# A change to a kernel

A Trainium2 kernel in raw Bass. Each change is traced through the code before it is run; then its result is given, and at the end why.

## The inputs

From the reference program:

~~~python
D_MODEL = 1024
BATCH = 1
SEQ = 2048
DEPTH = 1
GRID_W = 64
CTX_LEN = 256
DN_HEADS = 4
DN_HEAD_DIM = 128
DN_WIDTH = DN_HEADS * DN_HEAD_DIM
DN_CHUNK = 64
DN_CONV_W = 3
HY_WIDTH = 256
HY_BANDS = 16
HY_EMB = 1 + 2 * HY_BANDS
HY_ORDER = 64
HY_CONV_W = 3
HY_TARGET = 1e-2
HY_FAST = 0.3
HY_SLOW = 1.5
SC_WIDTH = 256
SC_CONV_W = 3
N_BRANCH = 3
A_COLS = 4 * DN_WIDTH + 4 * DN_HEADS
B_OFF = A_COLS
C_OFF = B_OFF + 3 * HY_WIDTH
G_OFF = C_OFF + 3 * SC_WIDTH
N_IN = G_OFF + N_BRANCH * D_MODEL
N_EXPERTS = 16
CAPACITY_FACTOR = 2
EXPERT_FF = 768
NORM_EPS = 1e-6
kernel_name = "hybrid_deltanet_hyena_shortconv_ecmoe_diffusion"
~~~

The reference program's inputs, by name, type and shape:

~~~text
x: float32 [1, 2048, 1024]
c: float32 [1, 1024]
ctx: float32 [1, 256, 1024]
c_ctx: float32 [1024]
ada_w: float32 [1, 1024, 6144]
ada_b: float32 [1, 6144]
norm1_g: float32 [1, 1024]
norm2_g: float32 [1, 1024]
w_in: float32 [1, 1024, 6672]
dn_conv_w: float32 [1, 3, 1536]
dn_a_log: float32 [1, 2, 4]
dn_dt_bias: float32 [1, 2, 4]
dn_norm_g: float32 [1, 128]
hy_conv_w: float32 [1, 3, 768]
hy_conv_b: float32 [1, 768]
hy_w1: float32 [1, 33, 64]
hy_b1: float32 [1, 64]
hy_w2: float32 [1, 64, 64]
hy_b2: float32 [1, 64]
hy_w3: float32 [1, 64, 512]
hy_freq: float32 [1, 64]
hy_d_bias: float32 [1, 256]
sc_conv_w: float32 [1, 3, 256]
w_branch_a: float32 [1, 512, 1024]
w_branch_b: float32 [1, 256, 1024]
w_branch_c: float32 [1, 256, 1024]
w_out: float32 [1, 1024, 1024]
router_w: float32 [1, 1024, 16]
exp_w_gate: float32 [1, 16, 1024, 768]
exp_w_up: float32 [1, 16, 1024, 768]
exp_w_down: float32 [1, 16, 768, 1024]
final_norm_g: float32 [1024]
~~~

## The kernel

This version passes the check below. Parts that the changes do not touch are left out, as marked.

~~~python
import math
from contextlib import ExitStack
import numpy as np
import concourse.bass as bass
from concourse import mybir
F32 = mybir.dt.float32
U32 = mybir.dt.uint32
ALU = mybir.AluOpType
ACT = mybir.ActivationFunctionType
AXX = mybir.AxisListType.X
ds = bass.ds
P = 128
D = 1024
KD = D // P
SEQ, CTX = 2048, 256
TOK = CTX + SEQ
TW = 512
NT = SEQ // TW
GRID_W = 64
HEADS, HD = 4, 128
DNW = HEADS * HD
A_COLS = 4 * DNW + 4 * HEADS
HW = 256
B_OFF = A_COLS
C_OFF = B_OFF + 3 * HW
G_OFF = C_OFF + 3 * HW
# ... lines 27 to 38 left out
R_HYW, R_HYB, R_SCW, R_HYD, R_DNW, R_MLP = 41, 59, 65, 71, 73, 109
N_ROWS = 112
# ... lines 41 to 44 left out
    ui, li, su, sl = r <= c, r >= c, r < c, r > c
# ... lines 46 to 95 left out
def build(nc, A, out, stop=99):
    scr = lambda name, shape: nc.dram_tensor(name, shape, F32).ap()
# ... lines 98 to 100 left out
    z_d, y_d = scr("z_d", (SEQ, HW)), scr("y_d", (SEQ, HW))
# ... lines 102 to 107 left out
    with ExitStack() as top:
        used = []
        def sem(name):
            used.append(nc.alloc_semaphore(name))
            return used[-1]
# ... lines 113 to 116 left out
        def sbt(stack, name, shape, dt=F32):
            return stack.enter_context(nc.sbuf_tensor(name, shape, dt))
        PS = [top.enter_context(nc.psum_tensor(f"bank{i}", [P, 512], F32)) for i in range(8)]
        settled = top.enter_context(nc.semaphore("settled"))
        def plainly(eng):
            eng.sem_inc(settled, 1)
        eye = sbt(top, "eye", [P, P])
        ones = sbt(top, "ones", [P, P])
        epst = sbt(top, "epst", [P, 1])
        cols = sbt(top, "cols", [P, N_ROWS])
# ... lines 127 to 129 left out
        PH = top.enter_context(ExitStack())
        hT = sbt(PH, "hT", [P, KD, SEQ])
        gst = top.enter_context(ExitStack())
        hTc = sbt(gst, "hTc", [P, KD, CTX])
        def h_of(k, off, n):
            return hTc[:, k, off:off + n] if off < CTX else hT[:, k, off - CTX:off - CTX + n]
# ... lines 136 to 163 left out
                def _(sp):
                    sp.dma_start(eye[:, :], A["t_eye"]).then_inc(rows_in, 16)
                    for b in range(4):
                        sp.dma_start(ada[:, b], A["ada_w"][0, :, b * 512:(b + 1) * 512].rearrange("(k p) c -> p k c", p=P)).then_inc(ada_in[b], 16)
                    sp.dma_start(cb[:, :, :], A["ctx"][0].rearrange("(j p) c -> p j c", p=P)).then_inc(x_in[0], 16)
                    for g in range(1, 5):
                        sp.wait_ge(ada_mm, g)
                        sp.dma_start(rows_of(g), A["x"][0, (g - 1) * TW:g * TW, :].rearrange("(j p) c -> p j c", p=P)).then_inc(x_in[g], 16)
# ... lines 172 to 431 left out
        toff = lambda n: 0 if n == 0 else CTX + (n - 1) * TW
# ... lines 433 to 439 left out
        with ExitStack() as st:
            TB, YB, SB, NTB = 3, 7, 4, 3
# ... lines 442 to 470 left out
            with nc.Block() as block:
# ... lines 472 to 568 left out
                def _(act):
# ... lines 570 to 602 left out
                    def to_nat(g):
                        r, w = turn_no[g], width(units[g][2])
                        act.wait_ge(tr_mm, r + 1)
                        if r >= NTB:
                            act.wait_ge(nat_st[r % NTB], nat_stored(r - NTB))
                        act.activation(nat[:, r % NTB, 0:w], PS[6 + r % 2][:, 0:w], ACT.Copy).then_inc(nat_ok, 1)
# ... lines 609 to 631 left out
                def _(dve):
# ... lines 633 to 655 left out
                    def normed(g):
                        q, w = norm_no[g], width(units[g][2])
                        scale = HD ** -0.5 if units[g][1] == 0 else 1.0
# ... lines 659 to 672 left out
                    def mod_out(b):
# ... lines 674 to 676 left out
                        dst = modb[:, b // 2, b % 2 * 512:(b % 2 + 1) * 512]
# ... lines 678 to 705 left out
                def _(sp):
                    sp.dma_start(wg[:, :, :], A["w_in"][0, :, 4 * DNW:A_COLS].rearrange("(k p) c -> p k c", p=P)).then_inc(gw_in, 16)
                    sp.dma_start(dtb[:, :], A["dn_dt_bias"].rearrange("a d h -> a (d h)").to_broadcast([P, 8])).then_inc(gw_in, 16)
                    sp.dma_start(alog[:, :], A["dn_a_log"].rearrange("a d h -> a (d h)").to_broadcast([P, 8])).then_inc(gw_in, 16)
                    sp.dma_start(tri[:, :, :], A["t_tri"]).then_inc(gw_in, 16)
# ... lines 711 to 781 left out
        with ExitStack() as st:
# ... lines 783 to 788 left out
            S, R, V, O = big("S", 2), big("R", 2), big("V", 2), big("O", 4)
# ... lines 790 to 801 left out
            def mixed(v, b, h, n, first):
                at = v[:, first, h, :]
                step = (1 - 2 * first) * HEADS * P + b
# ... lines 805 to 814 left out
            def turned(it, e, l, x):
                return it * (4 * (NL - 1)) + (e // 2 * (2 * (NL - 1)) + 2 * (l - 1) + x + 1)
# ... lines 817 to 828 left out
            with nc.Block() as block:
                @block.sync
                def _(sp):
# ... lines 832 to 842 left out
                    def step(it, w, inverse, more):
# ... lines 844 to 858 left out
                def _(pe):
# ... lines 860 to 925 left out
                    def step(it, w, inverse, more):
# ... lines 927 to 956 left out
                def _(act):
# ... lines 958 to 981 left out
                    def step(it, w, inverse, more):
# ... lines 983 to 986 left out
                def _(pool):
# ... lines 988 to 1012 left out
                    def step(it, w, inverse, more):
# ... lines 1014 to 1032 left out
                def _(dve):
# ... lines 1034 to 1047 left out
                    def base(it, e):
# ... lines 1049 to 1059 left out
                    def merges(it, e):
                        for l in range(NL):
# ... lines 1062 to 1066 left out
                            for x in halves:
                                dve.wait_ge(U_mm, merge(it, e, l, x))
                                t = mixed(T, b, 2 * x, 2, 0)
                                dve.tensor_tensor(t, t, PS[2 + x][:, 0:2 * P].rearrange("p (n t b) -> p n t b", t=2, b=b), ALU.subtract).then_inc(up_ok, 1)
# ... lines 1071 to 1074 left out
                    def step(it, w, inverse, more):
# ... lines 1076 to 1087 left out
                        if inverse:
                            base(it, nx)
                            attention(it, nx)
                        for e in es:
# ... lines 1092 to 1094 left out
                            dve.tensor_tensor(S[:, d], S[:, d], b4(5 + 2 * d), ALU.add).then_inc(s_ok, 1)
                            dve.wait_ge(o1_ok, item(it, e))
                            dve.tensor_tensor(O[:, e], O[:, e], b4(4 + 2 * d), ALU.add).then_inc(o_ok, 1)
                        if inverse:
                            merges(it, nx)
                    all_steps(dve, step)
        if stop == 5:
            return
        gst.close()
        recycle()
# ... lines 1105 to 1243 stand in the diff
        with ExitStack() as st:
            zb = sbt(st, "zb", [P, 2, HW])
            hb = sbt(st, "hb", [P, 2, 2 * HW])
            fw = sbt(st, "fw", [P, 2, NB, 2 * FK])
            az = sbt(st, "az", [2 * FK, 2, 3, NB, HW])
            b_in, b_free, a_mm, a_ev, a_st = [sem("b_in0"), sem("b_in1")], sem("b_free"), sem("a_mm"), sem("a_ev"), [sem("a_st0"), sem("a_st1")]
            NBLK = FN // NB
            LD = 16 * (2 * NB + 1)
            with nc.Block() as block:
                @block.sync
                def _(sp):
                    with sp.Fori(0, NBLK // 2) as i:
                        for b in range(2):
                            sp.wait_ge(b_free, i * 2 + b + 1)
                            for buf, src in ((zb, z_d), (hb, h_d)):
                                for n in range(NB):
                                    sp.dma_start(buf[n * FR:(n + 1) * FR, b], src.rearrange("(a n) c -> n a c", n=FN)[ds(i * 2 * NB + (b * NB + n), 1)]
                                                 .rearrange("n a c -> (n a) c")).then_inc(b_in[b], 16)
                            sp.dma_start(fw[:, b], A["t_fa"][:, ds(i * 2 + b, 1)].rearrange("p a n k -> p (a n) k")).then_inc(b_in[b], 16)
                @block.tensor
                def _(pe):
                    with pe.Fori(0, NBLK // 2) as i:
# ... lines 1266 to 1308 left out
        with ExitStack() as st:
# ... lines 1310 to 1316 left out
            with nc.Block() as block:
# ... lines 1318 to 1360 left out
                def _(act):
# ... lines 1362 to 1377 left out
                    dst = fb_d.rearrange("r n k c -> (r n) (k c)")
# ... lines 1379 to 1394 left out
                def _(pool):
                    def body(n, b, k):
                        for v in range(2):
                            pool.wait_ge(sp_pr, n * 4 + v * 2 + 5)
                            pool.tensor_tensor(yp[:, v, 0, :], yp[:, v, 0, :], yp[:, v, 1, :], ALU.add).then_inc(sp_y, 1)
                    blocks(pool, body)
        if stop == 9:
            return
        with ExitStack() as st:
# ... lines 1404 to 1408 left out
            with nc.Block() as block:
# ... lines 1410 to 1434 left out
                def _(dve):
# ... lines 1436 to 1441 left out
                    with dve.Fori(0, NBLK // 2) as i:
# ... lines 1443 to 1448 left out
                def _(act):
                    with act.Fori(0, NBLK // 2) as i:
                        for b in range(2):
                            act.wait_ge(d_ev, i * NB + b * (NB // 2) + NB // 2 + 4)
                            act.dma_start(y_d.rearrange("(a n) c -> a n c", n=FN)[:, ds(i * 2 * NB + b * NB, NB), :], ys[:, b]).then_inc(d_st[b], 16)
                    for b in range(2):
                        act.wait_ge(d_st[b], 16 * (NBLK // 2 + 1))
        if stop == 10:
# ... lines 1457 to 1462 stand in the diff
            yn, ty = sbt(st, "yn", [P, 2, 4, HW]), sbt(st, "ty", [P, 2, TW])
            o_in, o_free, sum_ok, osq_ok, oss_ok = [sem("o_in0"), sem("o_in1")], sem("o_free"), sem("sum_ok"), sem("osq_ok"), sem("oss_ok")
            oln, ort, on_ok, o_tr, ya_ok = sem("oln"), sem("ort"), sem("on_ok"), sem("o_tr"), sem("ya_ok")
            y_in, y_free, y_tr, y_ok1, y_ok2 = [sem("y_in0"), sem("y_in1")], sem("y_free"), sem("y_tr"), sem("y_ok1"), sem("y_ok2")
            with nc.Block() as block:
                @block.sync
                def _(sp):
                    with sp.Fori(0, 2) as i:
                        for b in range(2):
                            sp.wait_ge(y_free, i * 2 + b + 1)
                            sp.dma_start(yn[:, b], y_d[ds(i * 1024 + b * TW, TW), :].rearrange("(j p) c -> p j c", p=P)).then_inc(y_in[b], 16)
                    with sp.Fori(0, TILES // 2) as i:
                        for b in range(2):
                            sp.wait_ge(o_free, i * 2 + b + 1)
                            for buf, src, lead in ((ofb, o_d[0], CTX // P), (obb, o_d[1], CTX // P), (szb, sz_d, 0)):
                                sp.dma_start(buf[:, b], src[ds(i * 2 + (b + lead), 1)].rearrange("a p h t -> p (a h) t")).then_inc(o_in[b], 16)
                @block.gpsimd
                def _(pool):
                    with pool.Fori(0, 2) as i:
                        for b in range(2):
                            for h in range(2):
                                pool.wait_ge(y_ok1, i * 4 + b * 2 + h + 3)
                                plainly(pool)
                                v = x0T[:, h, ds(i * 1024 + b * TW, TW)]
                                pool.tensor_tensor(v, v, ty[:, h, :], ALU.mult).then_inc(y_ok2, 1)
                    with pool.Fori(0, TILES // 2) as i:
                        for b in range(2):
                            pool.wait_ge(o_in[b], i * 48 + 48)
                            pool.tensor_tensor(ofb[:, b], ofb[:, b], obb[:, b], ALU.add).then_inc(sum_ok, 1)
# ... lines 1492 to 1504 left out
                def _(dve):
# ... lines 1506 to 1508 left out
                    with dve.Fori(0, 2) as i:
                        for b in range(2):
                            for h in range(2):
                                dve.wait_ge(y_tr, i * 4 + b * 2 + h + 1)
                                dve.wait_ge(y_ok2, i * 4 + b * 2 + h + 1)
                                dve.scalar_tensor_tensor(ty[:, h, :], zT[:, h, ds(i * 1024 + b * TW, TW)], cols[:, R_HYD + h:R_HYD + h + 1],
                                                         PS[4 + h][:, :], ALU.mult, ALU.add).then_inc(y_ok1, 1)
                    with dve.Fori(0, TILES // 2) as i:
                        for b in range(2):
# ... lines 1518 to 1521 left out
                            dve.tensor_tensor(ofb[:, b], ofb[:, b], ss[:, b, :].unsqueeze(2).to_broadcast([P, HEADS, P]), ALU.mult).then_inc(on_ok, 1)
                            dve.wait_ge(o_tr, at)
                            dve.scalar_tensor_tensor(yaT[:, :, ds(i * 2 * P + b * P, P)], PS[b][:, :].rearrange("p (h t) -> p h t", t=P),
                                                     cols[:, R_NG:R_NG + 1], szb[:, b], ALU.mult, ALU.mult).then_inc(ya_ok, 1)
# ... lines 1526 to 1528 left out
                def _(pe):
                    pe.sem_inc(y_ok2, 2)
                    with pe.Fori(0, 2) as i:
                        for b in range(2):
                            pe.wait_ge(y_in[b], i * 16 + 16)
                            for h in range(2):
                                pe.wait_ge(y_ok1, i * 4 + b * 2 + h + 1)
                                for j in range(4):
                                    last = pe.transpose(PS[4 + h][:, j * P:(j + 1) * P], yn[:, b, j, h * P:(h + 1) * P], eye[:, :])
                                last.then_inc(y_tr, 1)
                            pe.wait_ge(y_tr, i * 4 + b * 2 + 2)
                            pe.sem_inc(y_free, 1)
                    with pe.Fori(0, TILES // 2) as i:
                        for b in range(2):
                            pe.wait_ge(on_ok, i * 2 + b + 1)
                            for h in range(HEADS):
                                last = pe.transpose(PS[b][:, h * P:(h + 1) * P], ofb[:, b, h, :], eye[:, :])
                            last.then_inc(o_tr, 1)
        if stop == 11:
# ... lines 1548 to 1554 stand in the diff
            raw_in, bw_in, mg_st = [sem("raw_in0"), sem("raw_in1")], [sem(f"bw_in{j}") for j in range(3)], [sem(f"mg_st{i}") for i in range(4)]
            p1_mm, p5_mm, c11_mm, u2_mm, c12_mm, u3_mm, c21_mm, o_mm = [sem(n) for n in ("p1_mm", "p5_mm", "c11_mm", "u2_mm", "c12_mm", "u3_mm", "c21_mm", "o_mm")]
            s1_ok, s2_ok, s3_ok, s4_ok = [sem(n) for n in ("s1_ok", "s2_ok", "s3_ok", "s4_ok")]
            t1_ok, t2_ok, t3_ok, t4_ok = [sem(n) for n in ("t1_ok", "t2_ok", "t3_ok", "t4_ok")]
            p1s_ok, p5s_ok, u2s_ok, c11_ok, c12_ok, c22_ok = [sem(n) for n in ("p1s_ok", "p5s_ok", "u2s_ok", "c11_ok", "c12_ok", "c22_ok")]
            sg_ok, pr_ok, add_ok = [[sem(f"{n}{i}") for i in range(4)] for n in ("sg_ok", "pr_ok", "add_ok")]
            quads = [(p, cp, j) for p in range(2) for cp in range(KD // 2) for j in range(3)]
            NQ = len(quads)
            QP = NQ // 2
            places = [(0, 0), (0, 1), (1, 1), (1, 0)]
            branch = [(yaT, 0, 4, "w_branch_a"), (x0T, 4, 2, "w_branch_b"), (ycT, 6, 2, "w_branch_c")]
            def w(q, r, c):
                return raw[:, q % 2, 4 * c:4 * c + 4, r * P:(r + 1) * P]
            def t(p, r, c):
                return hT[:, 4 * r:4 * r + 4, (2 * p + c) * TW:(2 * p + c + 1) * TW]
            X, Y, Z = [lambda q, b=b: PS[b + 3 * (q % 2)] for b in range(3)]
            O = lambda q, i: PS[6 + i % 2]
            sums = lambda q: sum(1 for v in quads[:q] if v[2] > 0)
            with nc.Block() as block:
                @block.sync
                def _(sp):
                    def load_raw(q):
                        _, cp, j = quads[q]
                        c0 = G_OFF + j * D + cp * 2 * P
                        sp.dma_start(raw[:, q % 2], A["w_in"][0, :, c0:c0 + 2 * P].rearrange("(k p) c -> p k c", p=P)).then_inc(raw_in[q % 2], 16)
# ... lines 1580 to 1602 left out
                def _(pe):
                    def product(bank, lhs, rhs, first):
                        for k in range(4):
                            mm = pe.matmul(bank[:, :], lhs[:, k, :], rhs[:, k, :], start=first and k == 0, stop=k == 3, skip_group_check=not first)
                        return mm
                    def branch_product(q, i):
                        p, cp, j = quads[q]
                        src, k0, nk, _ = branch[j]
# ... lines 1611 to 1615 left out
                        for k in range(nk):
                            mm = pe.matmul(O(q, i)[:, :], bw[:, k0 + k, r * P:(r + 1) * P], src[:, k, (2 * p + c) * TW:(2 * p + c + 1) * TW],
# ... lines 1618 to 1658 left out
                def _(act):
                    def kept(dst, bank, mm, ok, q):
                        act.wait_ge(mm, q + 1)
                        act.activation(dst[:, :], bank[:, :], ACT.Copy).then_inc(ok, 1)
# ... lines 1663 to 1683 left out
                def _(dve):
                    def gated(q, i):
                        dve.wait_ge(o_mm, 4 * q + i + 1)
                        dve.wait_ge(sg_ok[i], q + 1)
                        if quads[q][2] == 0:
                            if q >= 3:
                                dve.wait_ge(mg_st[i], 16 * (q // 3))
                            dst = mg[:, i, :]
                        else:
                            dst = sg[:, i, :]
                        dve.tensor_tensor(dst, sg[:, i, :], O(q, i)[:, :], ALU.mult).then_inc(pr_ok[i], 1)
                    def summed(q, i, bank, mm, other, other_ok, ok):
# ... lines 1696 to 1702 left out
                    def s1(q):
                        dve.wait_ge(raw_in[q % 2], 16 * (q // 2 + 1))
                        if q >= 1:
                            dve.wait_ge(p5_mm, q)
                        dve.tensor_tensor(S1[:, :, :], w(q, 1, 0), w(q, 1, 1), ALU.add).then_inc(s1_ok, 1)
                    def s2(q):
                        dve.wait_ge(s1_ok, q + 1)
                        if q >= 1:
                            dve.wait_ge(u2_mm, q)
                        dve.tensor_tensor(S2[:, :, :], S1[:, :, :], w(q, 0, 0), ALU.subtract).then_inc(s2_ok, 1)
                    def s3(q):
                        dve.wait_ge(s1_ok, q + 1)
                        dve.tensor_tensor(w(q, 1, 0), w(q, 0, 0), w(q, 1, 0), ALU.subtract).then_inc(s3_ok, 1)
                    def s4(q):
                        dve.wait_ge(s2_ok, q + 1)
                        if q >= 1:
                            dve.wait_ge(c12_mm, q)
                        dve.tensor_tensor(S4[:, :, :], w(q, 0, 1), S2[:, :, :], ALU.subtract).then_inc(s4_ok, 1)
                    def t1(p):
                        dve.wait_ge(p5_mm, QP * p)
                        dve.tensor_tensor(T1[:, :, :], t(p, 0, 1), t(p, 0, 0), ALU.subtract).then_inc(t1_ok, 1)
                    def t2(p):
                        dve.wait_ge(t1_ok, p + 1)
                        dve.wait_ge(u2_mm, QP * p)
                        dve.tensor_tensor(T2[:, :, :], t(p, 1, 1), T1[:, :, :], ALU.subtract).then_inc(t2_ok, 1)
                    def t3(p):
                        dve.wait_ge(t1_ok, p + 1)
                        dve.tensor_tensor(t(p, 0, 1), t(p, 1, 1), t(p, 0, 1), ALU.subtract).then_inc(t3_ok, 1)
                    def t4(p):
                        dve.wait_ge(t2_ok, p + 1)
                        dve.wait_ge(c21_mm, QP * p)
                        dve.tensor_tensor(T4[:, :, :], t(p, 1, 0), T2[:, :, :], ALU.subtract).then_inc(t4_ok, 1)
# ... lines 1735 to 1740 left out
                    for q in range(NQ + 1):
                        turn = q == QP - 1
# ... lines 1743 to 1774 left out
                def _(pool):
                    for q in range(NQ):
                        if quads[q][2] == 0:
                            continue
                        for i in range(4):
                            pool.wait_ge(pr_ok[i], q + 1)
                            pool.tensor_tensor(mg[:, i, :], mg[:, i, :], sg[:, i, :], ALU.add).then_inc(add_ok[i], 1)
# ... lines 1782 to 1791 left out
        with ExitStack() as st:
            XB, HB = 3, 3
# ... lines 1794 to 1797 left out
            s1 = sbt(st, "s1", [P, XB, 1])
# ... lines 1799 to 1803 left out
            with nc.Block() as block:
# ... lines 1805 to 1836 left out
                def _(pe):
# ... lines 1838 to 1842 left out
                    def turn(t):
                        pe.wait_ge(h2_ok, t + 1)
                        if t >= 1:
                            pe.wait_ge(h2_cp, t)
                        for k in range(KD):
                            last = pe.transpose(PS[4 + k // 4][:, k % 4 * P:(k % 4 + 1) * P], h2[:, t % HB, k * P:(k + 1) * P], eye[:, :])
                        last.then_inc(h2_tr, 1)
# ... lines 1850 to 2140 left out
                    def turn(i, b, at):
                        pe.wait_ge(xe_in[b], i * 32 + 32)
                        for k2 in range(KD // 2):
                            for k in (2 * k2, 2 * k2 + 1):
                                for j in range(2):
                                    last = pe.transpose(PS[k2][:, (k % 2 * 2 + j) * P:(k % 2 * 2 + j + 1) * P], xe[:, b, j, k * P:(k + 1) * P], eye[:, :])
                            last.then_inc(xe_tr, 1)
# ... lines 2148 to 2216 left out
                def _(sp):
                    for t in range(TILES):
                        sp.dma_start(x1b[:, t, :], x1_d[t * P:(t + 1) * P, :]).then_inc(n_in[t], 16)
                    for t in range(TILES):
                        sp.wait_ge(n_ok, t + 1)
                        sp.dma_start(out[0, t * P:(t + 1) * P, :], x1b[:, t, :]).then_inc(n_st, 16)
                    sp.wait_ge(n_st, 16 * TILES)
                @block.vector
                def _(dve):
                    for t in range(TILES):
                        dve.wait_ge(n_rt, t + 1)
                        dve.scalar_tensor_tensor(x1b[:, t, :], x1b[:, t, :], sf[:, t, :], fgb[:, :], ALU.mult, ALU.mult).then_inc(n_ok, 1)
# ... lines 2229 to 2254 left out
    A = {n: nc.dram_tensor(f"in_{n}", a.shape, F32, kind="ExternalInput").ap() for n, a in given.items()}
# ... lines 2256 to 2259 left out
~~~

## The check

Each version is built for the chip and then run in the instruction-level simulator with its race detector on. The run must end, and the outputs must be finite and agree with the reference within bounds. A version can fail by a data race, a semaphore race, a deadlock, NaN or inf, wrong values, a read of memory that it has not written, or a refusal by the build. The simulator fills memory that was never written with NaN and refuses most reads of bytes that still belong to an earlier tile.

## Change 1, to the kernel above

~~~diff
--- before.py
+++ after.py
@@ -1105,139 +1105,283 @@
         yst = top.enter_context(ExitStack())
         x0T = sbt(yst, "x0T", [P, 2, SEQ])
         ycT = sbt(yst, "ycT", [P, 2, SEQ])
-        yaT = sbt(yst, "yaT", [P, HEADS, SEQ])
-        zT = yaT[:, 0:2, :]
+        zT = sbt(yst, "zT", [P, 2, SEQ])
         with ExitStack() as st:
-            wh = sbt(st, "wh", [P, 6, KD, P])
-            x1s, cs = sbt(st, "x1s", [P, SEQ]), sbt(st, "cs", [P, SEQ])
-            tmp, tm2 = sbt(st, "tmp_h", [P, 2, TW]), sbt(st, "tm2", [P, TW])
-            nat = sbt(st, "nat_h", [P, 2, TW])
-            NH2 = 24
-            w_ok, w_free = [sem(f"wh_ok{k}") for k in range(6)], sem("wh_free")
-            mm_ok, ps_free, c1, c2, c3 = sem("mm_ok_h"), sem("ps_free_h"), sem("c1_h"), sem("c2_h"), sem("c3_h")
-            z_ok, z_tr, znat_ok, z_st, ch_ok, yc_ok, zc_ok = sem("z_ok"), sem("z_tr"), sem("znat_ok"), [sem("z_st0"), sem("z_st1")], sem("ch_ok"), sem("yc_ok"), sem("zc_ok")
-            kinds = [(kind, n) for kind in range(6) for n in range(NT)]
+            raw, S1, S2, S4 = sbt(st, "raw_h", [P, 2, KD, 2 * P]), *[sbt(st, n, [P, 4, P]) for n in ("S1_h", "S2_h", "S4_h")]
+            T1, T2, T3, T4 = [sbt(st, n, [P, 4, TW]) for n in ("T1_h", "T2_h", "T3_h", "T4_h")]
+            p1s, p5s, u2s = [sbt(st, n, [P, TW]) for n in ("p1s_h", "p5s_h", "u2s_h")]
+            cb, cs = sbt(st, "cb_h", [P, 3, TW]), sbt(st, "cs", [P, 4, TW])
+            tmp, tm2, nat = [sbt(st, n, [P, 2, TW]) for n in ("tmp_h", "tm2", "nat_h")]
+            raw_in, z_st = [sem("raw_in0_h"), sem("raw_in1_h")], [sem("z_st0"), sem("z_st1")]
+            p1_mm, p5_mm, c11_mm, u2_mm, c12_mm, u3_mm, c21_mm = [sem(n + "_h") for n in ("p1_mm", "p5_mm", "c11_mm", "u2_mm", "c12_mm", "u3_mm", "c21_mm")]
+            s1_ok, s2_ok, s3_ok, s4_ok, t1_ok, t2_ok, t3_ok, t4_ok = [sem(n + "_h") for n in ("s1_ok", "s2_ok", "s3_ok", "s4_ok", "t1_ok", "t2_ok", "t3_ok", "t4_ok")]
+            p1s_ok, p5s_ok, u2s_ok, c11_ok, c12_ok, c22_ok, x_free = [sem(n + "_h") for n in ("p1s_ok", "p5s_ok", "u2s_ok", "c11_ok", "c12_ok", "c22_ok", "x_free")]
+            prod_ok, mid_ok, tap_ok, post_ok, z_tr, znat_ok = [sem(n + "_h") for n in ("prod_ok", "mid_ok", "tap_ok", "post_ok", "z_tr", "znat_ok")]
+            quads = [(p, kind) for p in range(2) for kind in range(6)]
+            NQ, QP = 12, 6
+            places = [(0, 0), (0, 1), (1, 1), (1, 0)]
+            conv_kinds = (0, 1, 2, 5)
+            convs = lambda q, i: sum(4 for v in quads[:q] if v[1] in conv_kinds) + i + 1
+            prods = lambda q, i: 4 * quads[q][0] + i + 1
+            turned = lambda p, i: 4 * p + i + 1
+            def w(q, r, c):
+                return raw[:, q % 2, 4 * c:4 * c + 4, r * P:(r + 1) * P]
+            def t(p, r, c):
+                return hT[:, 4 * r:4 * r + 4, (2 * p + c) * TW:(2 * p + c + 1) * TW]
+            X, Y, Z = lambda q: PS[q % 2], PS[2], PS[3]
+            def at(v, q, i):
+                h, c = places[i]
+                return v[:, h, (2 * quads[q][0] + c) * TW:(2 * quads[q][0] + c + 1) * TW]
+            def summand(q, i):
+                kind = quads[q][1]
+                if kind == 3:
+                    return at(ycT, q, i)
+                if kind == 4:
+                    return cs[:, i, :]
+                return X(q)[:, :] if i == 3 else cb[:, i, :]
             with nc.Block() as block:
                 @block.sync
                 def _(sp):
-                    with sp.Fori(0, 2) as h:
-                        for kind in range(6):
-                            sp.wait_ge(w_free, h * 6 + kind + 1)
-                            sp.dma_start(wh[:, kind, :, :], A["w_in"][0, :, ds(h * P + (B_OFF + kind * HW), P)]
-                                         .rearrange("(k p) c -> p k c", p=P)).then_inc(w_ok[kind], 16)
+                    def load_raw(q):
+                        c0 = B_OFF + quads[q][1] * HW
+                        sp.dma_start(raw[:, q % 2], A["w_in"][0, :, c0:c0 + HW].rearrange("(k p) c -> p k c", p=P)).then_inc(raw_in[q % 2], 16)
+                    load_raw(0)
+                    load_raw(1)
+                    for q in range(1, NQ + 1):
+                        p, kind = quads[q - 1]
+                        if q + 1 < NQ:
+                            sp.wait_ge(c21_mm, q)
+                            load_raw(q + 1)
+                        if kind == 3:
+                            for i, (h, c) in enumerate(places):
+                                sp.wait_ge(znat_ok, turned(p, i))
+                                sp.dma_start(z_d[(2 * p + c) * TW:(2 * p + c + 1) * TW, h * P:(h + 1) * P].rearrange("(j p) c -> p j c", p=P),
+                                             nat[:, i % 2, :].rearrange("p (j c) -> p j c", c=P)).then_inc(z_st[i % 2], 16)
+                    for b in range(2):
+                        sp.wait_ge(z_st[b], 64)
                 @block.tensor
                 def _(pe):
-                    def turn(h, n):
-                        pe.wait_ge(z_ok, h * NT + n + 1)
-                        pe.wait_ge(znat_ok, h * NT + n + 1)
+                    def product(bank, lhs, rhs, first):
+                        for k in range(4):
+                            mm = pe.matmul(bank[:, :], lhs[:, k, :], rhs[:, k, :], start=first and k == 0, stop=k == 3, skip_group_check=not first)
+                        return mm
+                    def turn(q, i):
+                        p = quads[q][0]
+                        pe.wait_ge(post_ok, convs(q - 1, i))
+                        if turned(p, i) > 2:
+                            pe.wait_ge(znat_ok, turned(p, i) - 2)
                         for j in range(4):
-                            last = pe.transpose(PS[4 + n % 2][:, j * P:(j + 1) * P], tmp[:, n % 2, j * P:(j + 1) * P], eye[:, :])
+                            last = pe.transpose(PS[4 + i % 2][:, j * P:(j + 1) * P], at(zT, q, i)[:, j * P:(j + 1) * P], eye[:, :])
                         last.then_inc(z_tr, 1)
-                    with pe.Fori(0, 2) as h:
-                        for u, (kind, n) in enumerate(kinds):
-                            if n == 0:
-                                pe.wait_ge(w_ok[kind], h * 16 + 16)
-                            pe.wait_ge(ps_free, h * NH2 + u + 1)
-                            for k in range(KD):
-                                last = pe.matmul(PS[u % 4][:, :], wh[:, kind, k, :], h_of(k, toff(n + 1), TW),
-                                                 start=(k == 0), stop=(k == KD - 1))
-                            last.then_inc(mm_ok, 1)
-                            if n == NT - 1:
-                                pe.wait_ge(mm_ok, h * NH2 + u + 1)
-                                pe.sem_inc(w_free, 1)
-                            if 9 <= u < 13:
-                                turn(h, u - 9)
+                    for q in range(NQ):
+                        p, kind = quads[q]
+                        pe.wait_ge(raw_in[q % 2], 16 * (q // 2 + 1))
+                        if q >= 2:
+                            pe.wait_ge(x_free, q - 1)
+                        product(X(q), w(q, 0, 0), t(p, 0, 0), True).then_inc(p1_mm, 1)
+                        pe.wait_ge(s1_ok, q + 1)
+                        pe.wait_ge(t1_ok, p + 1)
+                        if q >= 1:
+                            pe.wait_ge(c12_ok, q)
+                        product(Z, S1, T1, True).then_inc(p5_mm, 1)
+                        if q >= 1:
+                            pe.wait_ge(c11_ok, q)
+                        product(Y, w(q, 0, 1), t(p, 1, 0), True).then_inc(c11_mm, 1)
+                        if kind == 3:
+                            turn(q, 0)
+                        pe.wait_ge(s2_ok, q + 1)
+                        pe.wait_ge(t2_ok, p + 1)
+                        pe.wait_ge(p1s_ok, q + 1)
+                        product(X(q), S2, T2, False).then_inc(u2_mm, 1)
+                        if kind == 3:
+                            turn(q, 1)
+                        pe.wait_ge(s4_ok, q + 1)
+                        pe.wait_ge(p5s_ok, q + 1)
+                        product(Z, S4, t(p, 1, 1), False).then_inc(c12_mm, 1)
+                        if kind == 3:
+                            turn(q, 2)
+                        pe.wait_ge(s3_ok, q + 1)
+                        pe.wait_ge(t3_ok, p + 1)
+                        pe.wait_ge(u2s_ok, q + 1)
+                        product(X(q), w(q, 1, 0), T3, False).then_inc(u3_mm, 1)
+                        if kind == 3:
+                            turn(q, 3)
+                        pe.wait_ge(t4_ok, p + 1)
+                        pe.wait_ge(c22_ok, q + 1)
+                        product(X(q), w(q, 1, 1), T4, False).then_inc(c21_mm, 1)
                 @block.scalar
                 def _(act):
-                    act.sem_inc(znat_ok, 2)
-                    for b in range(2):
-                        act.sem_inc(z_st[b], 16)
-                    with act.Fori(0, 2) as h:
-                        for u, (kind, n) in enumerate(kinds):
-                            sl = slice(n * TW, (n + 1) * TW)
-                            if kind == 5:
-                                act.wait_ge(ch_ok, h * NT + n + 1)
-                                act.wait_ge(yc_ok, h * NT + n + 1)
-                                plainly(act)
-                                act.activation(tm2[:, :], tmp[:, n % 2, :], ACT.Copy,
-                                               scale=cols[:, ds(h + (R_SCW + 2), 1)]).then_inc(c1, 1)
-                                continue
-                            act.wait_ge(mm_ok, h * NH2 + u + 1)
-                            plainly(act)
-                            src = PS[u % 4][:, :]
-                            if kind < 3:
-                                if kind == 2:
-                                    act.wait_ge(zc_ok, h * NT + n + 1)
-                                    act.wait_ge(z_tr, h * NT + n) if n else None
-                                    plainly(act)
-                                dst = (x0T[:, ds(h, 1), sl].rearrange("p a t -> p (a t)"), x1s[:, sl], tmp[:, n % 2, :])[kind]
-                                act.activation(dst, src, ACT.Identity, bias=cols[:, ds(h + (R_HYB + kind * 2), 1)],
-                                               scale=cols[:, ds(h + (R_HYW + 6 + kind * 2), 1)]).then_inc(c1, 1)
-                            elif kind == 3:
-                                act.activation(ycT[:, ds(h, 1), sl].rearrange("p a t -> p (a t)"), src, ACT.Copy).then_inc(c1, 1)
-                            else:
-                                act.activation(cs[:, sl], src, ACT.Copy).then_inc(c1, 1)
-                            if 10 <= u < 14:
-                                m = u - 10
-                                act.wait_ge(z_tr, h * NT + m + 1)
-                                act.wait_ge(z_st[m % 2], h * 32 + (m // 2) * 16 + 16)
-                                act.activation(nat[:, m % 2, :], PS[4 + m % 2][:, :], ACT.Copy).then_inc(znat_ok, 1)
-                                act.wait_ge(znat_ok, h * NT + m + 3)
-                                act.dma_start(z_d[m * TW:(m + 1) * TW, ds(h * P, P)].rearrange("(j p) c -> p j c", p=P),
-                                              nat[:, m % 2, :].rearrange("p (j c) -> p j c", c=P)).then_inc(z_st[m % 2], 16)
-                    for b in range(2):
-                        act.wait_ge(z_st[b], 80)
-                @block.gpsimd
-                def _(pool):
-                    pool.sem_inc(zc_ok, 2)
-                    with pool.Fori(0, 2) as h:
-                        for n in range(NT):
-                            pool.wait_ge(z_ok, h * NT + n + 1)
-                            plainly(pool)
-                            pool.tensor_copy(zT[:, ds(h, 1), n * TW:(n + 1) * TW].rearrange("p a t -> p (a t)"),
-                                             tmp[:, n % 2, :]).then_inc(zc_ok, 1)
+                    def kept(dst, bank, mm, used, ok, q):
+                        act.wait_ge(mm, q + 1)
+                        if q >= 1:
+                            act.wait_ge(used, q)
+                        act.activation(dst[:, :], bank[:, :], ACT.Copy).then_inc(ok, 1)
+                    def middle(q, i):
+                        p, kind = quads[q]
+                        h, c = places[i]
+                        if kind not in conv_kinds:
+                            return
+                        if kind == 5:
+                            act.wait_ge(prod_ok, prods(q, i))
+                            if convs(q, i) > 2:
+                                act.wait_ge(post_ok, convs(q, i) - 2)
+                            act.activation(tm2[:, i % 2, :], tmp[:, i % 2, :], ACT.Copy, scale=cols[:, R_SCW + 2 + h:R_SCW + 3 + h]).then_inc(mid_ok, 1)
+                            return
+                        act.wait_ge((c11_ok, c12_ok, c22_ok, c21_mm)[i], q + 1)
+                        if kind == 2 and convs(q, i) > 2:
+                            act.wait_ge(post_ok, convs(q, i) - 2)
+                        dst = (at(x0T, q, i), at(zT, q, i), tmp[:, i % 2, :])[kind]
+                        act.activation(dst, summand(q, i), ACT.Identity, bias=cols[:, R_HYB + kind * 2 + h:R_HYB + kind * 2 + h + 1],
+                                       scale=cols[:, R_HYW + 6 + kind * 2 + h:R_HYW + 6 + kind * 2 + h + 1]).then_inc(mid_ok, 1)
+                    def to_nat(q, i):
+                        p, kind = quads[q]
+                        if kind != 3:
+                            return
+                        act.wait_ge(z_tr, turned(p, i))
+                        if turned(p, i) > 2:
+                            act.wait_ge(z_st[i % 2], 16 * ((turned(p, i) - 1) // 2))
+                        act.activation(nat[:, i % 2, :], PS[4 + i % 2][:, :], ACT.Copy).then_inc(znat_ok, 1)
+                    for q in range(NQ):
+                        if q >= 1:
+                            middle(q - 1, 3)
+                        kept(p1s, X(q), p1_mm, c11_ok, p1s_ok, q)
+                        kept(p5s, Z, p5_mm, c22_ok, p5s_ok, q)
+                        middle(q, 0)
+                        to_nat(q, 0)
+                        kept(u2s, X(q), u2_mm, c12_ok, u2s_ok, q)
+                        middle(q, 1)
+                        to_nat(q, 1)
+                        to_nat(q, 2)
+                        middle(q, 2)
+                        to_nat(q, 3)
+                    middle(NQ - 1, 3)
                 @block.vector
                 def _(dve):
-                    dve.sem_inc(w_free, 6)
-                    dve.sem_inc(yc_ok, 1)
-                    dve.sem_inc(ps_free, 4)
-                    with dve.Fori(0, 2) as h:
-                        for u, (kind, n) in enumerate(kinds):
-                            at = h * NH2 + u + 1
-                            sl = slice(n * TW, (n + 1) * TW)
-                            if kind in (3, 4):
-                                dve.wait_ge(c1, at)
-                                dve.sem_inc(ps_free, 1)
-                                dve.sem_inc(c2, 1)
-                                dve.sem_inc(c3, 1)
-                                continue
-                            grid = lambda v: v.rearrange("p (r c) -> p r c", c=GRID_W)
-                            if kind == 5:
-                                dve.wait_ge(mm_ok, at)
-                                if n == 0:
-                                    dve.wait_ge(zc_ok, h * NT + NT + 2)
-                                dve.tensor_tensor(tmp[:, n % 2, :], cs[:, sl], PS[u % 4][:, :], ALU.mult).then_inc(ch_ok, 1)
-                                src, t, base, step = grid(tmp[:, n % 2, :]), grid(tm2[:, :]), R_SCW, 2
-                                dve.wait_ge(ch_ok, h * NT + n + 1)
-                                dve.sem_inc(ps_free, 1)
-                            else:
-                                dst = (x0T[:, ds(h, 1), sl].rearrange("p a t -> p (a t)"), x1s[:, sl], tmp[:, n % 2, :])[kind]
-                                src, t, base, step = grid(PS[u % 4][:, :]), grid(dst), R_HYW + kind * 2, 6
-                            dve.wait_ge(c1, at)
-                            dve.scalar_tensor_tensor(t[:, :, 1:GRID_W], src[:, :, 0:GRID_W - 1], cols[:, ds(h + base, 1)],
-                                                     t[:, :, 1:GRID_W], ALU.mult, ALU.add).then_inc(c2, 1)
-                            dve.wait_ge(c2, at)
-                            dve.scalar_tensor_tensor(t[:, :, 0:GRID_W - 1], src[:, :, 1:GRID_W], cols[:, ds(h + (base + 2 * step), 1)],
-                                                     t[:, :, 0:GRID_W - 1], ALU.mult, ALU.add).then_inc(c3, 1)
-                            dve.wait_ge(c3, at)
-                            if kind < 3:
-                                dve.sem_inc(ps_free, 1)
-                            if kind == 2:
-                                dve.tensor_tensor(tmp[:, n % 2, :], tmp[:, n % 2, :], x1s[:, sl], ALU.mult).then_inc(z_ok, 1)
-                            if kind == 5:
-                                yc = ycT[:, ds(h, 1), sl].rearrange("p a t -> p (a t)")
-                                dve.tensor_tensor(yc, yc, tm2[:, :], ALU.mult).then_inc(yc_ok, 1)
-                                dve.wait_ge(yc_ok, h * NT + n + 2)
+                    def summed(q, i, bank, mm, other, other_ok, ok):
+                        dve.wait_ge(mm, q + 1)
+                        dve.wait_ge(other_ok, q + 1)
+                        if q >= 1 and quads[q - 1][1] in conv_kinds:
+                            dve.wait_ge(post_ok, convs(q - 1, i))
+                        dve.tensor_tensor(summand(q, i), bank[:, :], other[:, :], ALU.add).then_inc(ok, 1)
+                    def product_of(q, i):
+                        if quads[q][1] != 5:
+                            return
+                        if i == 3:
+                            dve.wait_ge(c21_mm, q + 1)
+                        else:
+                            dve.wait_ge((c11_ok, c12_ok, c22_ok)[i], q + 1)
+                        if i < 2:
+                            dve.wait_ge(post_ok, convs(q - 3, 3))
+                        else:
+                            dve.wait_ge(post_ok, convs(q, i - 2))
+                        dve.wait_ge(x_free, q)
+                        last = dve.tensor_tensor(tmp[:, i % 2, :], cs[:, i, :], summand(q, i), ALU.mult)
+                        last.then_inc(prod_ok, 1)
+                    def post(q, i):
+                        p, kind = quads[q]
+                        h, c = places[i]
+                        if kind in (3, 4):
+                            if i == 3:
+                                dve.wait_ge(c21_mm, q + 1)
+                                dve.tensor_copy(summand(q, i), X(q)[:, :]).then_inc(x_free, 1)
+                            return
+                        grid = lambda v: v.rearrange("p (r c) -> p r c", c=GRID_W)
+                        if kind == 5:
+                            src, to, base, step = grid(tmp[:, i % 2, :]), grid(tm2[:, i % 2, :]), R_SCW + h, 2
+                        else:
+                            src, to, base, step = grid(summand(q, i)), grid((at(x0T, q, i), at(zT, q, i), tmp[:, i % 2, :])[kind]), R_HYW + kind * 2 + h, 6
+                        n = convs(q, i)
+                        dve.wait_ge(mid_ok, n)
+                        dve.scalar_tensor_tensor(to[:, :, 1:GRID_W], src[:, :, 0:GRID_W - 1], cols[:, base:base + 1], to[:, :, 1:GRID_W],
+                                                 ALU.mult, ALU.add).then_inc(tap_ok, 1)
+                        dve.wait_ge(tap_ok, 2 * n - 1)
+                        last = dve.scalar_tensor_tensor(to[:, :, 0:GRID_W - 1], src[:, :, 1:GRID_W], cols[:, base + 2 * step:base + 2 * step + 1],
+                                                        to[:, :, 0:GRID_W - 1], ALU.mult, ALU.add)
+                        last.then_inc(tap_ok, 1)
+                        dve.wait_ge(tap_ok, 2 * n)
+                        if kind == 2:
+                            dve.tensor_tensor(at(zT, q, i), at(zT, q, i), tmp[:, i % 2, :], ALU.mult).then_inc(post_ok, 1)
+                        elif kind == 5:
+                            dve.tensor_tensor(at(ycT, q, i), at(ycT, q, i), tm2[:, i % 2, :], ALU.mult).then_inc(post_ok, 1)
+                        else:
+                            dve.sem_inc(post_ok, 1)
+                        if i == 3:
+                            dve.sem_inc(x_free, 1)
+                    def s1(q):
+                        dve.wait_ge(raw_in[q % 2], 16 * (q // 2 + 1))
+                        if q >= 1:
+                            dve.wait_ge(p5_mm, q)
+                        dve.tensor_tensor(S1[:, :, :], w(q, 1, 0), w(q, 1, 1), ALU.add).then_inc(s1_ok, 1)
+                    def s2(q):
+                        dve.wait_ge(s1_ok, q + 1)
+                        if q >= 1:
+                            dve.wait_ge(u2_mm, q)
+                        dve.tensor_tensor(S2[:, :, :], S1[:, :, :], w(q, 0, 0), ALU.subtract).then_inc(s2_ok, 1)
+                    def s3(q):
+                        dve.wait_ge(s1_ok, q + 1)
+                        dve.tensor_tensor(w(q, 1, 0), w(q, 0, 0), w(q, 1, 0), ALU.subtract).then_inc(s3_ok, 1)
+                    def s4(q):
+                        dve.wait_ge(s2_ok, q + 1)
+                        if q >= 1:
+                            dve.wait_ge(c12_mm, q)
+                        dve.tensor_tensor(S4[:, :, :], w(q, 0, 1), S2[:, :, :], ALU.subtract).then_inc(s4_ok, 1)
+                    def t1(p):
+                        if p:
+                            dve.wait_ge(p5_mm, QP * p)
+                        dve.tensor_tensor(T1[:, :, :], t(p, 0, 1), t(p, 0, 0), ALU.subtract).then_inc(t1_ok, 1)
+                    def t2(p):
+                        dve.wait_ge(t1_ok, p + 1)
+                        if p:
+                            dve.wait_ge(u2_mm, QP * p)
+                        dve.tensor_tensor(T2[:, :, :], t(p, 1, 1), T1[:, :, :], ALU.subtract).then_inc(t2_ok, 1)
+                    def t3(p):
+                        if p:
+                            dve.wait_ge(u3_mm, QP * p)
+                        dve.tensor_tensor(T3[:, :, :], t(p, 1, 1), t(p, 0, 1), ALU.subtract).then_inc(t3_ok, 1)
+                    def t4(p):
+                        dve.wait_ge(t2_ok, p + 1)
+                        if p:
+                            dve.wait_ge(c21_mm, QP * p)
+                        dve.tensor_tensor(T4[:, :, :], t(p, 1, 0), T2[:, :, :], ALU.subtract).then_inc(t4_ok, 1)
+                    t1(0)
+                    s1(0)
+                    s2(0)
+                    t2(0)
+                    s4(0)
+                    s3(0)
+                    for q in range(NQ + 1):
+                        turn = q == QP - 1
+                        if q >= 1:
+                            product_of(q - 1, 3)
+                            post(q - 1, 2)
+                        if q % QP == 0 and q < NQ:
+                            t4(q // QP)
+                        if q < NQ:
+                            summed(q, 0, Y, c11_mm, p1s, p1s_ok, c11_ok)
+                            product_of(q, 0)
+                        if q >= 1:
+                            post(q - 1, 3)
+                        if q == NQ:
+                            break
+                        if q + 1 < NQ:
+                            s1(q + 1)
+                            s3(q + 1)
+                        if q % QP == 0:
+                            t3(q // QP)
+                        if turn:
+                            t1(1)
+                        summed(q, 1, Z, c12_mm, u2s, u2s_ok, c12_ok)
+                        product_of(q, 1)
+                        post(q, 0)
+                        if q + 1 < NQ:
+                            s2(q + 1)
+                        if turn:
+                            t2(1)
+                        summed(q, 2, X(q), u3_mm, p5s, p5s_ok, c22_ok)
+                        product_of(q, 2)
+                        if q + 1 < NQ:
+                            s4(q + 1)
+                        post(q, 1)
         if stop == 7:
             return
         EV = NB + NB // 2
@@ -1457,6 +1601,7 @@
             return
         recycle()
         TILES = SEQ // P
+        yaT = sbt(yst, "yaT", [P, HEADS, SEQ])
         with ExitStack() as st:
             ofb, obb, szb, sqb = [sbt(st, n, [P, 2, HEADS, P]) for n in ("ofb", "obb", "szb", "sqb")]
             ss = sbt(st, "ss_o", [P, 2, HEADS])
@@ -1548,7 +1693,8 @@
             return
         with ExitStack() as st:
             raw, S1, S2, S4 = sbt(st, "raw_w", [P, 2, KD, 2 * P]), *[sbt(st, n, [P, 4, P]) for n in ("S1", "S2", "S4")]
-            T1, T2, T4 = [sbt(st, n, [P, 4, TW]) for n in ("T1", "T2", "T4")]
+            T1, T2 = [zT[:, x, :].rearrange("p (k t) -> p k t", t=TW) for x in range(2)]
+            T4 = sbt(st, "T4", [P, 4, TW])
             bw = sbt(st, "bw", [P, KD, 2 * P])
             p1s, p5s, u2s = [sbt(st, n, [P, TW]) for n in ("p1s", "p5s", "u2s")]
             sg, mg = sbt(st, "sg_m", [P, 4, TW]), sbt(st, "mg", [P, 4, TW])
~~~

### Trace

1. Hunks in order.
 - Allocation: `yaT` leaves this scope, and `zT` becomes its own [P, 2, SEQ] tile.
 - Projection block: `wh`, `x1s` and the Pool stream go. `raw`, `S1`, `S2`, `S4`, `T1`..`T4`, `p1s`, `p5s`, `u2s`, `cb` and a two-slot `tm2` arrive. Banks are X = PS[0/1], Y = PS[2], Z = PS[3], and PS[4/5] for transposes. There are 32 semaphores, 12 unrolled quads (2 p by 6 kinds), and new sync, tensor, scalar and vector streams.
 - Line 1457 area: `yaT` is allocated on `yst` after the hyena phases.
 - Merge block: `T1`, `T2` become views of `zT`; `T4` stays a tile.

2. Space. In the merge block `zT` adds 2*2048*4 = 16 KiB and the two dropped tiles T1, T2 free 2*8 = 16 KiB, so its total equals the passing one. In the projection block hT is 64 KiB and x0T, ycT, zT are 48. raw 16, S 6, T 32, p1s/p5s/u2s 6, cb 6, cs 8, and tmp/tm2/nat 12 give 86. That is 198 KiB plus about 1.5 for eye, ones and cols, against about 208 usable per the Trainium skill's SBUF page. Lines 127 to 129 are left out, so the exact total cannot be formed; the printed parts fit.

3. Operand legality. `X, Y, Z = lambda q: PS[q % 2], PS[2], PS[3]` parses as a three-item tuple whose first item is the lambda, as the uses `X(q)`, `Y`, `Z` need. Each product is 512 fp32 columns, one bank. Every new DVE op has at most one PSUM tensor input: `summed` reads a bank and an SBUF tile, and taps read X(q) with an SBUF `to`. Merge views `zT[:, x, :].rearrange(... t=TW)` are [P, 4, 512], the shape of the old T1. Closed.

4. PE and banks, q = 0. P1 goes to PS[0] and `kept` copies it after `p1_mm` 1. U2 waits `p1s_ok` 1 before adding to PS[0]. P5 goes to PS[3], is copied, and the c12 product waits `p5s_ok` 1. U3 waits `u2s_ok` 1 and c21 waits `c22_ok` 1, which follows `summed(0, 2)` reading PS[0]. Does a later start clear a sum still wanted? PS[2] waits `c11_ok` q, PS[3] waits `c12_ok` q, and X(q) waits `x_free` q-1. For q = 2 that is one increment, made in `post(0, 3)` after ACT's `mid_ok` 4 and both taps are awaited. Two engines never meet in a bank here.

5. Vector start. `t1(0), s1(0), s2(0), t2(0), s4(0), s3(0)`: s2 waits `s1_ok` 1, t2 waits `t1_ok` 1, s4 waits `s2_ok` 1, and s3 overwrites w(1,0) after `s1_ok` 1. t3(0) comes after `summed(0, 0)`, which needs only `c11_mm` 1; PE issues c11 before it needs t3. t4(0) waits `t2_ok` 1. In trip q, `s2(q+1)` overwrites S2 after `summed(q, 1)` has waited `c12_mm` q+1, whose matmul waited `s4_ok`. Closed.

6. Convolution kinds, q = 0..2. `convs(0,i)` = 1..4, `convs(1,i)` = 5..8, `convs(2,i)` = 9..12. `summed(1, 0)` overwrites cb[:,0] after `post_ok` 1. ACT `middle(2, 0)` writes tmp[0] after `post_ok` 7, given by `post(1, 2)` at the head of trip 2. `middle(2, 1)` waits 8, from `post(1, 3)`; `middle(2, 2)` waits 9, from `post(2, 0)` in the same trip. These are reachable. Each tap waits the preceding one through `tap_ok`, so reads of what an earlier tap wrote are covered.

7. Transposes, q = 3. PE's `turn(3, i)` waits `post_ok` 9, 10, 11, 12. The last is `post(2, 3)`, issued in trip 3 after `summed(3, 0)`. ACT `to_nat(3, 2)` waits `z_st[0]` 16. SP reaches that store only after `c21_mm` 4 and `znat_ok` 1. Is this a cycle? PE needs for c21 of q = 3 the values `p5s_ok` 4, `u2s_ok` 4, `znat_ok` 2 and `c22_ok` 4. ACT gives the first three before `to_nat(3, 2)`, and `summed(3, 2)` gives the last. No cycle.

8. raw slots. `load_raw(q+1)` waits `c21_mm` q, so quad q-1, the slot's previous user, is finished. Quad 5's load waits `c21_mm` 4. Closed.

9. Kinds 3 and 4. `summed(3, i)` writes ycT and `summed(4, i)` writes cs[:, i]; `post(q, 3)` copies X into place 3 with `.then_inc(x_free, 1)`. So x_free rises once per quad, always inside `post(q, 3)`: 1 for q=0, 2 for q=1, 3 for q=2, 4 for q=3, 5 for q=4. PE at q = 5 waits `x_free` 4. Is that met? `post(3, 3)` is in vector trip 4, so yes.

10. Kind 5, q = 5, `product_of(5, 0)`. It waits `c11_ok` 6, given by `summed(5, 0)` just before. It then waits `post_ok` at `convs(2, 3)` = 12, met. It then runs `dve.wait_ge(x_free, q)`, which is x_free at least 5. Where is the fifth increment? Trip q = 5 on Vector reads, in order: `product_of(4, 3)` (returns at once, kind 4), `post(4, 2)` (returns, i is not 3), `summed(5, 0)`, `product_of(5, 0)`, then `if q >= 1: post(q - 1, 3)`. The fifth increment is in `post(4, 3)`, after the wait on the same in-order stream.

11. Can another engine supply it? Every `x_free` line: PE only waits, ACT and SP never name it, and Vector increments it only in `post` when i is 3. No initial `sem_inc` exists in this block, unlike the old `ps_free`. The counts at the wait are `post(0,3)` to `post(3,3)`, in trips 1 to 4: four. The wait for 5 cannot be met on any schedule.

12. Consequence. Vector stops at `product_of(5, 0)`. ACT can copy p1s, p5s for q = 5 and then stops in `middle(5, 0)` on `prod_ok` 1. PE runs P1, P5, c11, U2 and c12 of quad 5, then stops at U3 on `u2s_ok` 6. SP stops at `c21_mm` 6. No stream leaves the block.

13. Remaining places. For p = 1, `post_ok` switches from `.then_inc` at quad 5 to `dve.sem_inc` at quad 6, and `x_free` from `tensor_copy` at quad 10 to `sem_inc` at quad 11; whether these are well ordered matters only past quad 5, never reached. In the merge block, zT's last reader is the y loop of the preceding block, so the T1 view has no pending user there.

14. Weighing. Nothing printed in the earlier quads races or reads unwritten bytes, and the printed space fits. The self-wait in step 10 is certain on every schedule: Vector waits for x_free 5 before its own instruction that raises it from 4 to 5. The forecast is a deadlock at the first kind-5 quad.

Verdict before the run: it deadlocks (chance of passing: 3 in 100).

### Result

The version deadlocked.

~~~text
DeadlockException: Deadlock detected!
simulate(): machine quiescent with 23 timeline(s) still parked — deadlock:
  Core 0: DVE waits for an instruction of its own.
  The program has branches, so an instruction said to be still to come may never run.
  Core 0: DVE is stuck at I-7577 (TensorTensor, kernel.py:1278): x_free_h (Sem126) is 4 and must be >= 5. DVE I-7579 (TensorCopy, kernel.py:1286) would add 1, but comes 1 instruction after this wait, on the same engine; 7 more instructions would add to it.
  Core 0: PL is stuck at I-7898 (EventSemaphore): barrier_Pool_Activation_PE_DVE_SP_gather (Sem96) is 0 and must be >= 4. ACT I-7889 (Drain, just after kernel.py:1228) would add 1, but comes 79 instructions after I-7249, where ACT is stuck; 39 more instructions would add to it.
  Core 0: ACT is stuck at I-7249 (EventSemaphore, just before kernel.py:1228): prod_ok_
~~~

## Trying a fix

Steps 10 and 11 found this fault: the message's x_free_h at 4 needing 5 is `product_of(5, 0)`'s self-wait, and I-7579 is `post(4, 3)`'s copy. Only place 3 of `cs` comes from that copy, so of the `product_of` calls only `product_of(q, 3)` needs to be ordered after it. The message is cut at ACT's `prod_ok_`.

~~~diff
--- before.py
+++ after.py
@@ -1275,5 +1275,6 @@
                         else:
                             dve.wait_ge(post_ok, convs(q, i - 2))
-                        dve.wait_ge(x_free, q)
+                        if i == 3:
+                            dve.wait_ge(x_free, q)
                         last = dve.tensor_tensor(tmp[:, i % 2, :], cs[:, i, :], summand(q, i), ALU.mult)
                         last.then_inc(prod_ok, 1)
~~~

Places 0 to 2 of `cs` stay covered by the `c11_ok`, `c12_ok` and `c22_ok` waits. `product_of(5, 3)` and `product_of(11, 3)` follow `post(4, 3)` and `post(10, 3)`, so 5 and 11 are reachable. No space or count changes. The risk is a hidden fault: `post_ok` passes from `.then_inc` in quad 5 to `dve.sem_inc` in quad 6 with only `tap_ok` between, which the race detector may refuse. A pass is likelier. Chance of passing: 72 in 100.

The patched version passed the check.

The run confirms that 5 and 11 can be reached once the wait stands under `if i == 3:`; the version was not run on a chip. The patch cures the fault and gives up no needed order. The forecast's "with only `tap_ok` between" is false: `summed(6, 1)` waits `post_ok` 14 and `post(6, 0)` waits `mid_ok` 17 there, though `post_ok` 14 does not cover the increments to 15 and 16.

## Why change 1 failed

The rule comes from the code: a wait cannot be met by an increment that its own in-order engine issues later. Before the change Vector read `cs` after its `dve.wait_ge(c1, at)` in the kind-4 turns, whose increments ACT gave.

A chip would hang too: the code has no other source for the increment, and the Trainium skill's PSUM page makes VectorE's queue strict FIFO (chip not run).

The trace in hindsight. The forecast was right. Step 10 decided it by listing trip 5 of Vector in order, and step 11 closed it by finding no other source and counting four increments. One remark in step 5 is wrong, though harmless: `summed(0, 0)` needs not only `c11_mm` 1 but also `p1s_ok` 1, which ACT gives after `p1_mm` 1, so t3(0) is still reached.

Of the doubt left in step 13, the part on `x_free` has an answer in the code: `product_of(11, 3)` waits `x_free` 11 before `post(11, 3)` reaches its `sem_inc`. The switch on `post_ok` stands unchanged in the patched version, so the check accepts it there; on a chip it is not run. Step 2 rested partly on left-out lines for its total; the build went through, so space was no obstacle.

To carry over. When an unrolled, software-pipelined stream waits on a semaphore that only the same engine raises, write one trip in issue order and check that the awaited increment precedes the wait for every index. Here only the last place reads what the copy with that increment writes.
